# A change to a kernel

A Trainium2 kernel in raw Bass. Each change is traced through the code before it is run; then its result is given, and at the end why.

## The inputs

From the reference program:

~~~python
D_MODEL = 1024
BATCH = 1
SEQ = 512
DEPTH = 2
N_Q_HEADS = 8
N_KV_HEADS = 2
HEAD_DIM = 64
Q_GROUP = N_Q_HEADS // N_KV_HEADS
WINDOW = 128
BLOCK = 128
ROPE_THETA = 500000.0
ROT_DIM = HEAD_DIM // 4
ATTN_WIDTH = N_Q_HEADS * HEAD_DIM
KV_WIDTH = N_KV_HEADS * HEAD_DIM
NEG_INF = -1e30
CONV_WIDTH = D_MODEL // 2
CONV_K = 3
SSM_WIDTH = D_MODEL // 2
SSM_GROUP = 16
SSM_GROUPS = SSM_WIDTH // SSM_GROUP
SSM_STATE = 64
DT_MIN = 1e-3
DT_MAX = 1e-1
N_BRANCH = 3
GATE_WIDTH = N_BRANCH * D_MODEL
FFN_HIDDEN = -(-8 * D_MODEL // (3 * 256)) * 256
NORM_EPS = 1e-6
IN_SIZES = (ATTN_WIDTH, KV_WIDTH, KV_WIDTH, CONV_WIDTH, CONV_WIDTH, CONV_WIDTH, SSM_WIDTH, GATE_WIDTH)
IN_COLS = sum(IN_SIZES)
IN_SPLITS = tuple(int(v) for v in np.cumsum(IN_SIZES)[:-1])
DEPTH_2 = 1
V_DIM = 2 * HEAD_DIM
N_HEADS = D_MODEL // V_DIM
D_QK = 2 * N_HEADS * HEAD_DIM
D_V = N_HEADS * V_DIM
D_CONV = D_MODEL
CONV_WIDTH_2 = 31
D_FF = 4 * D_MODEL
N_BRANCH_2 = 2
N_MOD = 6
Q_BLOCK = 128
def setup_inputs(seed=0):
    out = dict(first_inputs(seed))
    for name, value in second_inputs(seed + 1).items():
        if name != "x":
            out[name + "_2"] = value
    return out
def setup_inputs(seed=0):
    import zlib
    import numpy as np
    out = dict(_drawn_inputs(seed))
    spreads = {}
    factors = {'ssm_a_re': 200.0,
     'lambda_q2_2': 8.0,
     'lambda_k2_2': 8.0,
     'b_gate': 4.754,
     'attn_sinks': 3.469,
     'ssm_a_im': 40.224,
     'ssm_b_re': 55.024,
     'ssm_b_im': 55.296,
     'ssm_c_re': 56.288,
     'ssm_c_im': 55.144,
     'ssm_log_dt': 44.096}
    for name, (base, spread) in spreads.items():
        noise = np.random.default_rng([zlib.crc32(name.encode()), seed]).standard_normal(out[name].shape)
        drawn = base * np.exp(spread * noise) if base else spread * noise
        out[name] = __import__('jax').numpy.asarray(drawn.astype(out[name].dtype))
    for name, factor in factors.items():
        out[name] = (out[name] * factor).astype(out[name].dtype)
    return out
~~~

## The kernel

This version passes the check below. Parts that the changes do not touch are left out, as marked.

~~~python
import concourse.bass as bass
from concourse import mybir
from contextlib import ExitStack, contextmanager
import itertools
import math
F32 = mybir.dt.float32
F32R = mybir.dt.float32r
ALU = mybir.AluOpType
ACT = mybir.ActivationFunctionType
AX = mybir.AxisListType
P = 128
T = 512
NB = T // P
D = 1024
KD = D // P
DEPTH = 2
# ... lines 17 to 24 left out
SSM_TILES = 4
STEP = 4
NC = T // STEP
# ... lines 28 to 36 left out
IN_U, IN_K, IN_V, IN_Q, IN_CB, IN_CC, IN_CX, IN_G = 2304, 512, 640, 0, 768, 1280, 1792, 2816
# ... lines 38 to 65 left out
    def __init__(self, eng, sem, reached=0):
        self.eng, self.sem, self.base, self.k = eng, sem, 0, reached
    def done(self, ins):
        ins.then_inc(self.sem, 1)
        self.k += 1
        self.eng.wait_ge(self.sem, self.base + self.k)
# ... lines 72 to 82 left out
def build(nc, d):
    with ExitStack() as top:
        stage = [""]
        def sb(stack, name, shape, dt=F32):
            return stack.enter_context(nc.sbuf_tensor("sb_" + stage[0] + name, shape, dt))
        all_sems = []
        def sem(name):
            s = top.enter_context(nc.semaphore(name))
            all_sems.append(s)
            return s
# ... lines 93 to 96 left out
        ident = sb(top, "ident", [P, P])
        band = sb(top, "band", [P, 2 * P])
        ones = sb(top, "ones", [P, 2])
# ... lines 100 to 106 left out
        (a_hi, a_hi_32), (a_lo, a_lo_32), (b_hi, b_hi_32), (b_lo, b_lo_32), (c_pair, c_pair_32) = (
            both_kinds(n) for n in ("a_hi", "a_lo", "b_hi", "b_lo", "c_pair"))
# ... lines 109 to 111 left out
        norm_gains = sb(top, "norm_gains", [P, 2, KD])
        ps = top.enter_context(nc.psum_tensor("ps", [P, 8, T], F32))
# ... lines 114 to 117 left out
        powers = sb(first_block, "powers", [P, 2, STEP - 1, DEPTH, 16])
# ... lines 119 to 133 left out
        scaled = sem("scaled")
        next_hi = sem("next_hi")
        next_square = sem("next_square")
# ... lines 137 to 143 left out
        spread = sem("spread")
# ... lines 145 to 150 stand in the diff
                assert nums == list(range(nums[0], nums[-1] + 1))
                nc.sync.sem_clear(range(nums[0], nums[-1] + 1))
        before = [0]
        def place(u, turn0):
            return (before[0] + u) % SLOTS, turn0 + (before[0] + u) // SLOTS
        def load_unit(sp, u, src, turn0=0):
# ... lines 157 to 163 left out
        def round_unit(act, u, turn0=0):
# ... lines 165 to 168 left out
            act.activation(w_hi[:, s, :], raw[:, s, :], ACT.Copy).then_inc(hi_done[s], 1)
# ... lines 170 to 176 left out
        def multiply_unit(pe, u, outs, rhs, first, last, turn0=0, only=None, ready=None, between=None,
# ... lines 178 to 182 left out
            for o, out in enumerate(outs):
# ... lines 184 to 187 left out
                for i, (hi, lo) in enumerate(rhs):
                    if ready is not None and o == 0:
                        ready(i)
                    at = i * n + o * P
# ... lines 192 to 205 left out
        def dve_add_squares(dve, steps, sq, before=0, turn=0):
# ... lines 207 to 238 left out
        def dve_rest(dve, steps, tiles, gain, h_hi, h_lo, sq, total=0):
# ... lines 240 to 252 left out
        LAM = [(powers[:, 0, i, :, :], powers[:, 1, i, :, :]) for i in range(STEP - 1)]
# ... lines 254 to 268 left out
        def act_keep_row(act, row):
            act.wait_ge(spread, 1)
            act.activation(row, ps[:, SPREAD_BANK, :], ACT.Copy).then_inc(row_kept, 1)
        def act_normed(act, tiles, src, h_hi):
            for kt in tiles:
                act.wait_ge(normed, kt + 1)
                act.activation(h_hi[:, kt, :], src[:, kt, :], ACT.Copy).then_inc(h_hi_done, 1)
# ... lines 276 to 284 left out
        SUM_BANK, SPREAD_BANK = 7, 6
# ... lines 286 to 310 left out
        at1 = {g: i for i, g in enumerate(G1)}
        KV_AT = at1[("kv", 0)]
        ATT_AT = at1[("co", 3)]
# ... lines 314 to 319 stand in the diff
        ANGLES_AT = {2: 0, 5: 1, 7: 2, 10: 3}
# ... lines 321 to 327 stand in the diff
        c_powers = sem("c_powers")
# ... lines 329 to 335 stand in the diff
        ssm_y_free = sem("ssm_y_free")
# ... lines 337 to 362 left out
        first_spread = sem("first_spread")
# ... lines 364 to 372 stand in the diff
        vt_done = sem("vt_done")
        conv_done = sem("conv_done")
# ... lines 375 to 377 left out
        parts = sem("parts")
        part_kept = sem("part_kept")
        glu_done = sem("glu_done")
        rope_sin = sem("rope_sin")
        tap_made = sem("tap_made")
        tap_summed = sem("tap_summed")
        half_w_done = sem("half_w_done")
# ... lines 385 to 391 stand in the diff
        x_renewed = sem("x_renewed")
# ... lines 393 to 439 left out
        def mixer1(l, loaded, rounded, following):
# ... lines 441 to 443 left out
            with ExitStack() as st:
                h_hi, h_lo = a_hi, a_lo
                s_hi, s_lo = c_pair[:, 0:4, :], c_pair[:, 4:8, :]
                ga, gs = b_hi_32, b_lo_32
                m = sb(st, "m", [P, KD, T])
                u = sb(st, "u", [P, 4, T])
                qkv = sb(st, "qkv", [P, 7 * T])
                trig = sb(st, "trig", [P, 2, 2 * T])
                bT = sb(st, "bT", [P, 2, 4, P])
                cT = sb(st, "cT", [P, 2, 4, P])
# ... lines 454 to 458 left out
                bias = biases[:, l, :]
# ... lines 460 to 465 left out
                q = qkv[:, 0:4 * T].rearrange("p (a t) -> p a t", a=4)
                k = qkv[:, 4 * T:6 * T].rearrange("p (a t) -> p a t", a=2)
                vtok = qkv[:, 6 * T:7 * T].rearrange("p (n c) -> p n c", n=NB)
                n_pow = STEP + 1
# ... lines 470 to 476 stand in the diff
                arg, argr = (ga[:, i:i + 2, :].rearrange("p a t -> p (a t)") for i in (4, 6))
                xo = gs[:, 0:2, :].rearrange("p r (j c) -> p r j c", j=4)
# ... lines 479 to 484 stand in the diff
                pt = trig[:, 1, :].rearrange("p (h b q) -> p h b q", h=4, b=2)
                def pcol(name, i, w=1):
                    return par[:, P1[name][0] + i:P1[name][0] + i + w]
# ... lines 488 to 494 left out
                with nc.Block(no_gpsimd_drain=True) as block:
                    @block.sync
                    def _(sp):
# ... lines 498 to 508 left out
                        for t, src in ((rot[:, :], d["const"][:, CONST["rot1"][0]:CONST["rot1"][1]]),
# ... lines 510 to 516 stand in the diff
                        for gi, (name, p) in enumerate(G1):
# ... lines 518 to 526 left out
                            else:
                                at = {"u": IN_U, "kv": IN_K, "q": IN_Q, "cc": IN_CC, "cx": IN_CX, "cb": IN_CB,
# ... lines 529 to 546 left out
                    def _(pe):
# ... lines 548 to 550 left out
                            pe.matmul(ps[:, 7 - i % 2, :], rot[:, :], src, start=True, stop=True).then_inc(c7_full, 1)
# ... lines 552 to 590 stand in the diff
                            for n in range(STEP):
                                pe.matmul(ps[:, 4, n * NC:T], lags[:, n, :], u[:, ct, 0:T - n * NC], start=n == 0, stop=False,
                                          skip_group_check=True)
                            for n in range(STEP):
# ... lines 595 to 612 left out
                        def probs(a):
# ... lines 614 to 617 left out
                            for hh in range(GROUP):
                                for b in range(0 if n else 1, 2):
                                    at = (hh * 2 + b) * P
# ... lines 621 to 634 left out
                        for gi, (name, p) in enumerate(G1):
# ... lines 636 to 668 left out
                            for i in range(n_u):
# ... lines 670 to 689 left out
                                if l and gi == 0 and i == 1:
                                    pe_sum(pe, ga, SUM_BANK, square_sum, 1)
                                if i == 0 and 1 <= a <= 8:
# ... lines 693 to 710 stand in the diff
                                pe.wait_ge(lags_done, SSM_TILES)
                                rotate(0, k[:, 0, :])
                                for n in range(NB):
                                    ins = pe.transpose(ps[:, 6, n * P:(n + 1) * P], vT[:, n * P:(n + 1) * P], ident[:, :])
# ... lines 715 to 721 left out
                    def _(act):
# ... lines 723 to 733 left out
                        def squared_x(tiles):
                            for kt in tiles:
                                out = ga[:, kt, :] if kt < 4 else ps[:, kt, :]
                                act.activation(out, x[:, kt, :], ACT.Square).then_inc(squares, 1)
# ... lines 738 to 763 left out
                        act.activation(trig[:, 0, 0:T].rearrange("p (n c) -> p n c", n=STEP),
                                       ps[:, SPREAD_BANK, :].rearrange("p (c n) -> p n c", n=STEP), ACT.Copy).then_inc(row_kept, 1)
# ... lines 766 to 774 left out
                        def angles(ct):
# ... lines 776 to 778 left out
                            args.done(act.activation(argr[:, :], argr[:, :], ACT.Identity, bias=bias[:, 26:27]))
                        def sines(ct):
                            act.wait_ge(frac_done, ct + 1)
                            if ct:
# ... lines 783 to 798 stand in the diff
                            act.wait_ge(s_max, 2 * a + 2)
# ... lines 800 to 807 left out
                        def pt_copy(a):
# ... lines 809 to 812 left out
                            act.activation(pt[:, :, b0:, :], src[:, :, b0:, :], ACT.Copy).then_inc(pt_done, 1)
# ... lines 814 to 820 left out
                        def prod_round(dst, src, scale, wait=True):
# ... lines 822 to 824 left out
                            act.activation(dst, src, ACT.Copy, scale=scale).then_inc(prod_hi, 1)
                        act.wait_ge(h_lo_done, len(rest) + KD)
                        for gi, (name, p) in enumerate(G1):
                            a = gi - ATT_AT
                            two = slice(2 * p, 2 * p + 2)
# ... lines 830 to 837 stand in the diff
                            prefetch(START1[gi] + 1 + AHEAD)
# ... lines 839 to 850 left out
                            if name == "ao" and p == 0:
                                multiplied(act, START1[at1[("gs", 3)]] + 1)
                                act.wait_ge(ys_done, 4)
                                prod_round(h_hi[:, 0:4, :], u[:, :, :], 0.5, wait=False)
# ... lines 855 to 860 stand in the diff
                                emptied(act, gi - 1)
                                act_next(act, range(2 * p - 2, 2 * p), next_gain, b_hi, [a_hi_32[:, 4, :]] + MS, lambda kt: None)
                            if name in ("q", "cc", "kv"):
                                full(act, gi)
                                if name == "kv":
                                    act.wait_ge(ssm_y, SSM_TILES)
                                    step.done(act.activation(k[:, 0, :], src[:, 0, :], ACT.Copy))
                                    act.activation(vT, src[:, 1, :], ACT.Copy).then_inc(done, 1)
                                else:
                                    if name == "cc" and p == 1:
                                        emptied(act, at1[("cx", 0)])
                                    act.activation(q[:, two, :] if name == "q" else cc, src, ACT.Copy).then_inc(done, 1)
                            elif name in ("gc", "ga", "gs"):
# ... lines 874 to 877 left out
                                if name == "ga" and p == 0:
                                    act.wait_ge(ssm_x, SSM_TILES)
                                if name == "gs" and p == 0:
                                    act.wait_ge(ssm_y, SSM_TILES)
# ... lines 882 to 884 left out
                                step.done(act.activation(dst[:, 0, :], src[:, 0, :], ACT.Tanh, scale=0.5,
                                                         bias=bias[:, b:b + 1]))
                                act.activation(dst[:, 1, :], src[:, 1, :], ACT.Tanh, scale=0.5,
                                               bias=bias[:, b + 1:b + 2]).then_inc(done, 1)
# ... lines 889 to 891 left out
                            elif name == "gl":
# ... lines 893 to 895 left out
                                act.activation(q[:, 0:2, :], src, ACT.Tanh, scale=0.5).then_inc(done, 1)
# ... lines 897 to 901 left out
                    def _(dve):
# ... lines 903 to 1038 left out
                        def c_matrices(ct):
                            if ct >= 2:
                                dve.wait_ge(ssm_y, ct - 1)
                            shape = [P, 4, n_pow, 32]
# ... lines 1043 to 1046 left out
                            w1, w2 = (scr[:, i * 2 * T:i * 2 * T + 4 * n_pow * 32].rearrange("p (j k h) -> p j k h", j=4, k=n_pow)
# ... lines 1048 to 1050 left out
                            step.done(tt(w2, c_im, g_im, ALU.mult))
                            step.done(tt(out[:, 0, :, :, :], w1, w2, ALU.subtract))
                            step.done(tt(w1, c_re, g_im, ALU.mult))
# ... lines 1054 to 1064 stand in the diff
                            step.done(tt(bpow[:, 0, :, :], w1, w2, ALU.subtract))
# ... lines 1066 to 1071 stand in the diff
                        pl = Count(dve, prod_lo)
                        def prod_rest(dst_lo, dst_hi, src, scale):
# ... lines 1074 to 1080 left out
                        def states(ct):
                            dve.wait_ge(trig_done, ct + 1)
                            dve.wait_ge(bu_full, ct + 1)
# ... lines 1084 to 1232 left out
        def ffn1(l, loaded, rounded, following):
# ... lines 1234 to 1249 left out
            with ExitStack() as st:
# ... lines 1251 to 1261 left out
                with nc.Block(no_gpsimd_drain=True) as block:
# ... lines 1263 to 1321 left out
                    def _(pe):
# ... lines 1323 to 1387 left out
                        pe.wait_ge(mod_read, 1)
# ... lines 1389 to 1394 stand in the diff
                        for n in range(rounded, SLOTS):
# ... lines 1396 to 1398 left out
                        act.wait_ge(ada_par, 32 if mixes else 64)
                        act.activation(c_col[:, 1, :], c_col[:, 0, :], ACT.Tanh, scale=0.5).then_inc(ada_th, 1)
                        def gate(c, u, turn0):
                            multiplied(act, u, turn0)
                            if isinstance(c, int) and c == 0:
                                act.wait_ge(scaled, 1)
# ... lines 1405 to 1416 left out
                        def both_squares(tiles):
                            for kt in tiles:
                                if kt < 4:
                                    act.wait_ge(down_free, 2 * last - 1)
# ... lines 1421 to 1428 stand in the diff
                        multiplied(act, 2)
# ... lines 1430 to 1440 left out
                        for n in range(ups):
# ... lines 1442 to 1444 left out
                            if n == ups - 1:
                                act.wait_ge(ada_parts, 1)
                                for part, bank in zip(of_parts, part_banks):
                                    act.activation(part, bank, ACT.Copy).then_inc(ada_kept, 1)
# ... lines 1449 to 1459 left out
                    def _(dve):
# ... lines 1461 to 1536 left out
                        for at, n in ((0, 16), (16, 8)):
                            there = l * (2 * ADA_BLOCKS) + at
                            dst, b, src = mod[:, there:there + n], b_ada[:, at:at + n], ps[:, 6, at:at + n]
# ... lines 1540 to 1556 stand in the diff
                                else:
# ... lines 1558 to 1566 stand in the diff
            down_at, up_at = (1, 3), (0, 2)
# ... lines 1568 to 1576 left out
            h_hi, h_lo, sq, sums = b_hi, b_lo, c_pair_32, a_hi_32
            hid_hi, hid_lo = hid[:, 0, :, :, :], hid[:, 1, :, :, :]
            th, act_in = pairs[:, 0, :, :], pairs[:, 1, :, :]
            scale = ffn_gains
# ... lines 1581 to 1782 left out
        at2 = {g: i for i, g in enumerate(G2)}
        COL2 = {"ua": 0, "ub": D, "q": 2 * D, "k": 3 * D, "v": 4 * D, "gc": 5 * D, "ga": 6 * D}
# ... lines 1785 to 1790 stand in the diff
        ITEMS2 = [(h, n) for h in range(HEADS2) for n in range(NB)]
# ... lines 1792 to 1807 left out
        def mixer2(st, loaded, rounded, following):
# ... lines 1809 to 1838 left out
            def sum_at(i):
                hd, n = ITEMS2[i]
                at = 4 * n + hd % 4
                return first_sums[hd // 4][:, at:at + 1]
            of_parts = [sq[:, 7, :], sq[:, 0, :], k[:, 0, :], k[:, 1, :]]
            tap_sum, tap_prod = gc[:, 4, :], [gc[:, 5 + m, :] for m in range(3)]
            half_w = pr[:, 1, 1, 256:256 + SIDE_TAPS * KD]
            def pcol(name, i=0, w=1):
                return par[:, P2[name][0] + i:P2[name][0] + i + w]
# ... lines 1848 to 1853 left out
            def sync(sp):
# ... lines 1855 to 1866 left out
                for gi in range(len(G2)):
# ... lines 1868 to 1871 left out
                    if gi == at2[("wo", 0)]:
                        sp.wait_ge(spilled, 16)
                        sp.wait_ge(s_full, len(ITEMS2))
                        sp.dma_start(q[:, :, :].rearrange("p k t -> p (k t)"), spill).then_inc(x_back, 16)
                for n in range(SLOTS):
                    load_unit(sp, UNITS2 + n, following(n))
            def gpsimd(pool):
                pool_steps, roped = Count(pool, pool_step), Count(pool, rope_done)
                summed = Count(pool, tap_summed)
                for un in range(UNITS2 + AHEAD):
                    if un == 0:
                        pool.wait_ge(mean_done, 1)
                        for cols, done in ((slice(NB, 2 * NB), rstd_done), (slice(0, NB), first_root)):
                            pool.tensor_tensor(rstd[:, cols], rstd[:, cols], neg_half[:, cols], ALU.pow)\
# ... lines 1886 to 1900 stand in the diff
# ... lines 1901 to 1915 left out
                for n in range(2):
                    root = rstd[:, NB * n:NB * n + NB]
                    pool.wait_ge(mean_done, 5 + n)
                    pool.tensor_tensor(root, root, neg_half[:, 0:NB], ALU.pow).then_inc(rstd_done, 1)
                pool.wait_ge(x_back, 16)
                for kt in range(KD):
# ... lines 1922 to 1930 left out
                    if kt < ON_POOL[0]:
# ... lines 1932 to 1941 stand in the diff
# ... lines 1942 to 1979 left out
                def sum_parts(src, tiles, bank):
# ... lines 1981 to 1984 left out
                    ins.then_inc(parts, 1)
# ... lines 1986 to 2109 left out
            def scalar(act):
# ... lines 2111 to 2124 left out
                def exps(i):
# ... lines 2126 to 2130 left out
                    for c in range(2):
                        ed.done(act.activation(pr[:, i % 2, c, 0:w], ps[:, 4 + c, 0:w], ACT.Exp,
                                               bias=stat[i % 2][:, 2 + c:3 + c],
                                               accum_out=stat[i % 2][:, 5:6] if c else sum_at(i)))
                def pt_copy(i):
# ... lines 2136 to 2138 left out
                    act.activation(pt[:, i % 2, 0:w], ps[:, 6, 0:w], ACT.Copy).then_inc(pt_done, 1)
# ... lines 2140 to 2148 left out
                def prod_round(dst, src, scale):
                    n_prod[0] += 1
                    act.wait_ge(prod_ready, n_prod[0])
                    act.activation(dst, src, ACT.Copy, scale=scale).then_inc(prod_hi, 1)
                for gi, (name, p) in enumerate(G2):
# ... lines 2154 to 2165 left out
                    tap_half = gi - CONV_AT
                    if 0 <= tap_half < 2 * KD:
                        kt = tap_half // 2
# ... lines 2169 to 2181 stand in the diff
                            act.activation(sq[:, kt, :], conv[:, kt, :], ACT.Square).then_inc(squares, 1)
                    for half in range(HALVES):
                        if (gi, half) in KEEP_AT:
# ... lines 2185 to 2187 left out
                            act.wait_ge(parts, n + 1)
                            act.activation(of_parts[n], ps[:, bank, :], ACT.Copy).then_inc(part_kept, 1)
# ... lines 2190 to 2200 left out
                        for hd in HEADS_AT.get((gi, half), []):
                            act.wait_ge(clipped, hd + 1)
# ... lines 2203 to 2205 left out
                    if name == "wo" and p == 3:
                        act.wait_ge(xy_done, 7)
                        act.activation(conv[:, 6, :], src[:, 0, :], ACT.Square).then_inc(squares, 1)
                        step.done(act.activation(att[:, 6, :], src[:, 0, :], ACT.Identity, scale=gain_post[:, 6:7], bias=0.0))
                    full(act, gi)
                    if name == "ua":
                        if p:
                            act.wait_ge(glu_done, p)
                        act.activation(glu_a, src, ACT.Copy).then_inc(done, 1)
                    elif name == "ub":
                        act.activation(glu_b, src, ACT.Tanh, scale=0.5).then_inc(done, 1)
                    elif name in ("q", "k"):
                        if name == "q" and p == 0:
                            act.wait_ge(glu_done, 4)
                        if name == "q":
                            act.activation(q[:, two, :], src, ACT.Copy, scale=HD ** -0.5).then_inc(done, 1)
                        else:
                            act.activation(k[:, two, :], src, ACT.Copy).then_inc(done, 1)
                    elif name == "v":
                        if p == 2:
                            act.wait_ge(conv_done, 2 * KD)
# ... lines 2227 to 2271 left out
            def vector(dve):
# ... lines 2273 to 2280 left out
                first, second = rstd[:, 0:NB], rstd[:, NB:2 * NB]
# ... lines 2282 to 2315 left out
                step.done(stt(x_squares, ps[:, SUM_BANK, NB:2 * NB], 1.0 / D, first, ALU.mult, ALU.mult))
                step.done(tt(x_squares, x_squares, first, ALU.mult))
                cd = Count(dve, conv_done)
# ... lines 2319 to 2325 stand in the diff
                        if j == 0:
                            step.done(ts(acc, src, w, None, ALU.mult))
                        else:
# ... lines 2329 to 2335 stand in the diff
                def maxima(i):
# ... lines 2337 to 2607 left out
        half = rot // 2
# ... lines 2609 to 2624 left out
def _lay_out(v):
# ... lines 2626 to 2636 left out
    bT = np.zeros((DEPTH, 4, 2, 16, 2, 4, 2, 64), np.float32)
    cT = np.zeros((DEPTH, 2, 64, 2, 4, 4, 2, 16), np.float32)
    bS = np.zeros((DEPTH, 2, 64, 2, 4, 4, 2, 16), np.float32)
    for n, (bn, cn) in enumerate((("ssm_b_re", "ssm_c_re"), ("ssm_b_im", "ssm_c_im"))):
        b = f[bn].reshape(DEPTH, 4, 4, 2, 64, 16)
        c = f[cn].reshape(DEPTH, 4, 4, 2, 16, 64)
        for g in range(2):
# ... lines 2644 to 2649 stand in the diff
        _cols(f["norm_final"]), _cols(s2["c"]), _cols(s2["b_ada"]), _cols(s2["pre_norm1"]), _cols(s2["post_norm1"]),
        _cols(s2["conv_b"]), _cols(s2["conv_ln_g"]), _cols(s2["conv_ln_b"]),
        _cols(s2["conv_b_out"]), _cols(s2["head_norm"]), _cols(s2["pre_norm2"]), _cols(s2["post_norm2"]),
# ... lines 2653 to 2659 stand in the diff
        ins[n] = f[n]
# ... lines 2661 to 2678 left out
~~~

## The check

Each version is built for the chip and then run in the instruction-level simulator with its race detector on. The run must end, and the outputs must be finite and agree with the reference within bounds. A version can fail by a data race, a semaphore race, a deadlock, NaN or inf, wrong values, a read of memory that it has not written, or a refusal by the build. The simulator fills memory that was never written with NaN and refuses most reads of bytes that still belong to an earlier tile.

## Change 1, to the kernel above

~~~diff
--- before.py
+++ after.py
@@ -145,6 +145,8 @@
         normed = sem("normed")
         h_hi_done = sem("h_hi_done")
         h_lo_done = sem("h_lo_done")
+        square_weights = a_lo_32[:, 0, 0:32 * KD].rearrange("p (k m) -> p k m", k=KD)
+        square_picks, squares_kept = a_lo_32[:, 2, 0:2], a_lo_32[:, 1, :]
         def phase_end(*sets):
             for sems in sets:
                 nums = sorted(s.num for s in sems)
@@ -314,6 +316,8 @@
         MATRICES_AT = {3: 0, 5: 1, 7: 2, 9: 3}
         INPUTS_AT = {4: 0, 6: 1, 8: 2, 11: 3}
         MID_OUTPUTS_AT = {6: 0, 8: 1, 13: 3}
+        U_SPREAD_AT = {2: (0, 1, 2), 10: (3, )}
+        B_LOADED_AT = {5: 1, 7: 2, 9: 3}
         END_OUTPUTS_AT = {10: 2}
         C_POWERS_AT = {4: 1, 6: 2, 8: 3}
         B_POWERS_AT = {4: 0, 6: 1, 8: 2, 10: 3}
@@ -321,7 +325,8 @@
         SINES_AT = {3: 0, 6: 1, 8: 2, 11: 3}
         SINES_AT_0 = 3
         STATES_AT = {5: 0, 7: 1, 9: 2, 12: 3}
-        LAGS_AT = {5: 0, 7: 1, 9: 2, 11: 3}
+        LAGS_AT = {4: 0, 6: 1, 8: 2, 11: 3}
+        LAG_BANK = 5
         GELU_AT = {6: 0, 8: 1, 11: 2, 13: 3}
         ITEMS = [(n, g) for n in range(NB) for g in range(NKV)]
         lag_full = sem("lag_full")
@@ -329,7 +334,7 @@
         b_powers = sem("b_powers")
         lags_done = sem("lags_done")
         turns_done = sem("turns_done")
-        bu_half = sem("bu_half")
+        spread_full = sem("spread_full")
         bu_full = sem("bu_full")
         ssm_x = sem("ssm_x")
         ssm_y = sem("ssm_y")
@@ -364,9 +369,9 @@
         x_scaled = sem("x_scaled")
         pair_scaled = sem("pair_scaled")
         spilled = sem("spilled")
-        clipped = sem("clipped")
+        clipped = steps_laid = sem("clipped_steps_laid")
         rstd_kept = sem("rstd_kept")
-        x_back = sem("x_back")
+        x_back = b_loaded = sem("x_back_b_loaded")
         heads_done = sem("heads_done")
         exps_done = sem("exps_done")
         vt_full = sem("vt_full")
@@ -385,7 +390,7 @@
         rope_done = sem("rope_done")
         pool_step = sem("pool_step")
         first_tile = sem("first_tile")
-        xy_done = sem("xy_done")
+        xy_done = u_spread = sem("xy_done_u_spread")
         sums_added = sem("sums_added")
         row_copied = sem("row_copied")
         y_scaled = sem("y_scaled")
@@ -470,7 +475,8 @@
                 cl_w = 2 * 4 * n_pow * 32
                 cpow = [qkv[:, b * cl_w:(b + 1) * cl_w].rearrange("p (r j k h) -> p r j k h", r=2, j=4, k=n_pow)
                         for b in range(2)]
-                bpow = qkv[:, 2 * cl_w:2 * cl_w + 2 * (STEP - 1) * P].rearrange("p (r q x) -> p r q x", r=2, q=STEP - 1)
+                bpow = qkv[:, 2 * cl_w:2 * cl_w + 8 * P].rearrange("p (r j x) -> p r j x", r=2, j=4)
+                by_step = sb(st, "by_step", [P, 2, 16, STEP])
                 scr = ga[:, 0:4, :].rearrange("p a t -> p (a t)")
                 cross = scr[:, 0:2 * T].rearrange("p (r j c) -> p r j c", r=2, j=4)
                 v1, v2 = ga[:, 2, :], ga[:, 3, :]
@@ -479,6 +485,7 @@
                 lags = gs[:, 2, :].rearrange("p (d x) -> p d x", d=STEP)
                 yn = gs[:, 3, :]
                 gconv, vT, yw = gs[:, 4:6, :], gs[:, 6, :], gs[:, 7, :]
+                u_steps = [gs[:, 4 + min(ct, 2), :] for ct in range(SSM_TILES)]
                 bS = trig[:, 1, :].rearrange("p (r x) -> p r x", r=2)
                 sines_t = trig[:, 0, :].rearrange("p (f j c) -> p f j c", f=2, j=4)
                 sc = trig[:, 0, :].rearrange("p (h k) -> p h k", h=4)
@@ -510,7 +517,7 @@
                                        (trow[:, :], d["const"][:, CONST["t"][0]:CONST["t"][0] + NC]),
                                        (cos_t, d["const"][:, CONST["cos1"][0]:CONST["cos1"][1]]),
                                        (sin_t[:, :], d["const"][:, CONST["sin1"][0]:CONST["sin1"][1]]),
-                                       (bT[:, :, :, :], d["bT"][l, :, :, :, :]), (cT[:, :, :, :], d["cT"][l, :, :, :, :]),
+                                       (bT[:, :, :, :], d["bT"][l, 0, :, :, :, :]), (cT[:, :, :, :], d["cT"][l, :, :, :, :]),
                                        (bS, d["bS"][l, :, :, :])):
                             sp.dma_start(t, src).then_inc(small_in, 16)
                         win = d["w_in"]
@@ -552,39 +559,33 @@
                         def matrices(ct):
                             if ct:
                                 pe.wait_ge(b_powers, ct)
-                                pe.wait_ge(lags_done, ct)
+                            pe.wait_ge(steps_laid, 2 * ct + 2)
                             for part in range(2):
-                                for n in range(STEP - 1):
-                                    for j in range(4):
-                                        s = 4 * ct + j
-                                        pe.matmul(ps[32 * j:32 * j + 32, 6 + part, n * P:(n + 1) * P],
-                                                  LAM[STEP - 2 - n][part][:, l, s:s + 1].to_broadcast([P, 32]), ident[:, :],
-                                                  start=True, stop=True)
+                                for j in range(4):
+                                    ins = pe.matmul(ps[:, 6 + part, j * P:(j + 1) * P], bpow[:, part, j, :], ident[:, :],
+                                                    start=True, stop=True)
+                            ins.then_inc(spread_full, 1)
+                        def lag_matrices(ct):
                             pe.wait_ge(c_powers, ct + 1)
                             for j in range(4):
-                                r = slice(32 * j, 32 * j + 32)
                                 for part in range(2):
-                                    ins = pe.matmul(ps[r, 6, (STEP - 1) * P:STEP * P],
+                                    ins = pe.matmul(ps[32 * j:32 * j + 32, LAG_BANK, 0:P],
                                                     bS[:, part, ct * P + 32 * j:ct * P + 32 * j + 32],
                                                     cpow[ct % 2][:, part, j, 0:STEP, :],
                                                     start=part == 0, stop=part == 1)
                             ins.then_inc(lag_full, 1)
                         def inputs(ct):
                             pe.wait_ge(b_powers, ct + 1)
+                            pe.wait_ge(u_spread, 16 * 4 * max(3, ct + 1))
+                            pe.wait_ge(lags_done, ct + 1)
                             if ct:
                                 pe.wait_ge(ssm_y_free, ct)
-                            for half in range(2):
-                                if half:
-                                    pe.wait_ge(bu_half, ct + 1)
+                            for j in range(4):
                                 for part in range(2):
-                                    for n in range(STEP):
-                                        for j in (half, half + 2):
-                                            r = slice(32 * j, 32 * j + 32)
-                                            w = bT[r, part, ct, :] if n == STEP - 1 else bpow[r, part, n, :]
-                                            at = 256 * half + P * part
-                                            ins = pe.matmul(ps[:, 4 + j // 2, at:at + P], w, u[r, ct, n * NC:(n + 1) * NC],
-                                                            start=n == 0, stop=n == STEP - 1)
-                                ins.then_inc(bu_full if half else bu_half, 1)
+                                    at = 256 * (j % 2) + P * part
+                                    ins = pe.matmul(ps[:, 4 + j // 2, at:at + P], bpow[:, part, j, :],
+                                                    u_steps[ct][:, j * NC:(j + 1) * NC], start=True, stop=True)
+                            ins.then_inc(bu_full, 1)
                         def outputs(ct):
                             pe.wait_ge(ssm_x, ct + 1)
                             pe.wait_ge(lags_done, ct + 1)
@@ -693,18 +694,21 @@
                                     values(a - 1)
                                 if i == 0 and gi in MID_OUTPUTS_AT:
                                     outputs(MID_OUTPUTS_AT[gi])
+                                    if MID_OUTPUTS_AT[gi] + 1 < SSM_TILES:
+                                        lag_matrices(MID_OUTPUTS_AT[gi] + 1)
                             if gi in INPUTS_AT:
-                                if INPUTS_AT[gi] == 0:
-                                    pe.wait_ge(scaled, 2)
                                 inputs(INPUTS_AT[gi])
                             if gi in END_OUTPUTS_AT:
                                 outputs(END_OUTPUTS_AT[gi])
+                                lag_matrices(END_OUTPUTS_AT[gi] + 1)
                             if gi in MATRICES_AT:
                                 if MATRICES_AT[gi] == 0:
                                     pe.wait_ge(small_in, 7 * 16)
                                     if l == 0:
                                         pe.wait_ge(par_dve, 3)
                                 matrices(MATRICES_AT[gi])
+                                if MATRICES_AT[gi] == 0:
+                                    lag_matrices(0)
                             if gi == KV_AT + 2:
                                 emptied(pe, KV_AT)
                                 pe.wait_ge(b_powers, SSM_TILES)
@@ -783,16 +787,34 @@
                                 act.wait_ge(ssm_x, ct)
                             trigs.done(act.activation(trig[:, 0, :], arg[:, :], ACT.Sin, scale=-TURN))
                         def keep_lags(ct):
-                            act.wait_ge(b_powers, ct + 1)
+                            act.wait_ge(lag_full, ct + 1)
                             if ct:
                                 act.wait_ge(ssm_y, ct)
                             for j in range(4):
                                 r = slice(32 * j, 32 * j + 32)
-                                ins = act.activation(lags[r, :, r], ps[r, 6, (STEP - 1) * P:STEP * P].rearrange("p (d h) -> p d h", d=STEP),
+                                ins = act.activation(lags[r, :, r], ps[r, LAG_BANK, 0:P].rearrange("p (d h) -> p d h", d=STEP),
                                                      ACT.Copy)
                                 if j < 3:
                                     step.done(ins)
                             ins.then_inc(lags_done, 1)
+                        def spread_u(ct):
+                            act.wait_ge(scaled, ct // 2 + 1)
+                            if ct == 3:
+                                act.wait_ge(bu_full, 3)
+                            for j in range(4):
+                                act.dma_start(u_steps[ct][:, j * NC:(j + 1) * NC], u[32 * j:32 * j + 32, ct, :])                                    .then_inc(u_spread, 16)
+                        def lay_steps(ct):
+                            if ct:
+                                act.wait_ge(bu_full, ct)
+                            else:
+                                act.wait_ge(c_powers, 1)
+                            for part in range(2):
+                                step_powers = by_step[:, part, 4 * ct:4 * ct + 4, :].unsqueeze(2)
+                                act.activation(bpow[:, part, :, :].rearrange("p j (h n) -> p j h n", n=STEP),
+                                               step_powers.to_broadcast([P, 4, 32, STEP]), ACT.Copy).then_inc(steps_laid, 1)
+                        def load_b(ct):
+                            act.wait_ge(b_powers, ct)
+                            act.dma_start(bT[:, :, :, :], d["bT"][l, ct, :, :, :, :]).then_inc(b_loaded, 16)
                         def exps(a):
                             n, g = ITEMS[a]
                             lo = 0 if n else P
@@ -830,8 +852,12 @@
                             done = acc_free[gi % 2]
                             if 1 <= a <= 8:
                                 pt_copy(a - 1)
-                            if gi in LAGS_AT:
-                                keep_lags(LAGS_AT[gi])
+                            for ct in U_SPREAD_AT.get(gi, ()):
+                                spread_u(ct)
+                            if gi in MATRICES_AT:
+                                lay_steps(MATRICES_AT[gi])
+                            if gi in B_LOADED_AT:
+                                load_b(B_LOADED_AT[gi])
                             if gi - 1 in GELU_AT:
                                 act.wait_ge(gelu_in, GELU_AT[gi - 1] + 1)
                                 act.activation(yw, yw, ACT.Tanh, scale=math.sqrt(2 / math.pi)).then_inc(gelu_th, 1)
@@ -855,6 +881,8 @@
                             if name not in HALF:
                                 prefetch(START1[gi] + 2 + AHEAD)
                             src = banks(gi)
+                            if gi in LAGS_AT:
+                                keep_lags(LAGS_AT[gi])
                             if name == "mx" and p:
                                 if p == 1:
                                     full(act, at1[("so", 3)])
@@ -1054,11 +1082,12 @@
                             step.done(tt(w2, c_im, g_re, ALU.mult))
                             cp.done(stt(out[:, 1, :, :, :], w1, -1.0, w2, ALU.mult, ALU.subtract))
                         def b_matrices(ct):
-                            dve.wait_ge(lag_full, ct + 1)
-                            shape = [P, STEP - 1, P]
-                            b_re, b_im = (bT[:, r, ct, :].unsqueeze(1).to_broadcast(shape) for r in range(2))
-                            l_re, l_im = (ps[:, 6 + r, 0:(STEP - 1) * P].rearrange("p (n x) -> p n x", n=STEP - 1) for r in range(2))
-                            w1, w2 = (scr[:, i * 2 * T:i * 2 * T + (STEP - 1) * P].rearrange("p (n x) -> p n x", n=STEP - 1)
+                            dve.wait_ge(spread_full, ct + 1)
+                            if ct:
+                                dve.wait_ge(b_loaded, 16 * ct)
+                            b_re, b_im = (bT[:, r, :, :] for r in range(2))
+                            l_re, l_im = (ps[:, 6 + r, :].rearrange("p (j x) -> p j x", j=4) for r in range(2))
+                            w1, w2 = (scr[:, i * 2 * T:i * 2 * T + T].rearrange("p (j x) -> p j x", j=4)
                                       for i in range(2))
                             step.done(tt(w1, l_re, b_re, ALU.mult))
                             step.done(tt(w2, l_im, b_im, ALU.mult))
@@ -1066,6 +1095,10 @@
                             step.done(tt(w1, l_im, b_re, ALU.mult))
                             step.done(tt(w2, l_re, b_im, ALU.mult))
                             bp.done(tt(bpow[:, 1, :, :], w1, w2, ALU.add))
+                        for n in range(STEP - 1):
+                            step.done(dve.tensor_copy(by_step[:, :, :, n], powers[:, :, STEP - 2 - n, l, :]))
+                        step.done(dve.memset(by_step[:, 0, :, STEP - 1], 1.0))
+                        step.done(dve.memset(by_step[:, 1, :, STEP - 1], 0.0))
                         c_matrices(0)
                         n_prod = [0]
                         pr = Count(dve, prod_ready)
@@ -1389,6 +1422,13 @@
                         go_down(last - 1, last_u + ups + 2, 0, 1, (last - 1) % 2, bank=LAST_DOWN_BANK, stop=False)
                         go_down(last, last_u + ups + 3, 0, 1, last % 2, bank=LAST_DOWN_BANK, start=False,
                                 tile_done=None if mixes else down_tile)
+                        if not mixes:
+                            for kt in range(KD):
+                                pe.wait_ge(next_square, kt + 1)
+                                g = slice(32 * (kt % 4), 32 * (kt % 4) + 32)
+                                ins = pe.matmul(ps[g, 0, :], square_weights[:, kt, :], a_hi_32[:, kt, :], start=kt < 4,
+                                                stop=kt >= 4)
+                            ins.then_inc(parts, 1)
                     @block.scalar
                     def _(act):
                         act_rest(act, rest, gain, h_hi, sq, lambda kt: act.wait_ge(x_ready, rest.index(kt) + 1))
@@ -1421,8 +1461,9 @@
                                 else:
                                     act.wait_ge(tile_added, kt - 3)
                                 act.activation(a_hi_32[:, kt, :], x[:, kt, :], ACT.Square).then_inc(next_square, 1)
-                                act.activation(a_lo_32[:, kt, :], x[:, kt, :], ACT.Square, scale=norm_gains[:, 0, kt:kt + 1])\
-                                    .then_inc(next_square, 1)
+                            if KD - 1 in tiles:
+                                act.wait_ge(parts, 1)
+                                act.activation(squares_kept, ps[:, 0, :], ACT.Copy).then_inc(part_kept, 1)
                         act_keep_row(act, row[:, :])
                         gate(0, 1, 0)
                         round_unit(act, SLOTS)
@@ -1540,17 +1581,17 @@
                             (step if at == 0 else Count(dve, mod_read)).done(
                                 tt(dst.rearrange("p (g m) -> p g m", m=NB), src.rearrange("p (m g) -> p g m", m=NB),
                                    b.rearrange("p (g m) -> p g m", m=NB), ALU.add))
+                        if not mixes:
+                            gain_f = norm_gains[:, 0, :]
+                            step.done(dve.memset(square_weights[:, :, :], 1.0))
+                            step.done(tt(square_weights[:, :, 1], gain_f, gain_f, ALU.mult))
+                            step.done(dve.tensor_reduce(square_picks, ident[:, :].rearrange("p (j c) -> p c j", c=32)[:, 0:2, :],
+                                                        AX.X, ALU.add))
                         multiplied(dve, last_u + ups + 1)
                         df.done(tt(x[:, 0:4, :], x[:, 0:4, :], ps[:, 0:4, :], ALU.add))
                         if mixes:
                             dve_next(dve, step, range(4), next_gain, a_hi, a_lo, [b_hi_32[:, kt, :] for kt in range(4)])
                         else:
-                            def add_squares(kt):
-                                for n, sums in enumerate((a_hi_32, a_lo_32)):
-                                    dve.wait_ge(next_square, 2 * kt + n + 1)
-                                    step.done(tt(sums[:, 0, :], sums[:, 0, :], sums[:, kt, :], ALU.add))
-                            for kt in range(1, 4):
-                                add_squares(kt)
                             for kt in range(4, KD):
                                 if kt < KD - 1:
                                     dve.wait_ge(down_tile, kt - 3)
@@ -1558,9 +1599,6 @@
                                     multiplied(dve, total - 1)
                                 Count(dve, tile_added, kt - 4).done(
                                     tt(x[:, kt, :], x[:, kt, :], ps[:, LAST_DOWN_BANK + kt - 4, :], ALU.add))
-                                if kt > 4:
-                                    add_squares(kt - 1)
-                            add_squares(KD - 1)
                 phase_end(ffn_sems)
         def ffn2(loaded, rounded, hid, pairs):
             chunks, ups, per = CHUNKS2, 2, 4
@@ -1785,6 +1823,14 @@
         CONV_AT = 2
         SIDE_TAPS = 6
         FIRST_SIDE = TAPS - SIDE_TAPS
+        ROTATED_FROM = 4
+        def side_taps(half):
+            kt = half // 2
+            return range(3, SIDE_TAPS) if half % 2 else range(1 if kt >= ROTATED_FROM else 0, 3)
+        def taps_made(half):
+            return sum(len(side_taps(h)) for h in range(half))
+        def taps_summed(half):
+            return taps_made(half) - (half + 1) // 2
         TAP_BANK = 5
         FIRST_BANK = 4
         LN_AT = 18
@@ -1886,15 +1932,15 @@
                                 .then_inc(done, 1)
                     half = (un - 1) // 2 - CONV_AT
                     if un % 2 == 0 and 0 <= half < 2 * KD:
-                        for m in range(3):
-                            if half % 2 == 0 and m == 0:
-                                if half:
-                                    pool.wait_ge(conv_done, half)
+                        if half and half % 2 == 0:
+                            pool.wait_ge(conv_done, half)
+                        for n, j in enumerate(side_taps(half)):
+                            if half % 2 == 0 and n == 0:
                                 continue
-                            pool.wait_ge(tap_made, 3 * half + m + 1)
-                            first = half % 2 == 0 and m == 1
-                            summed.done(pool.tensor_tensor(tap_sum, tap_prod[0] if first else tap_sum, tap_prod[m],
-                                                           ALU.add))
+                            pool.wait_ge(tap_made, taps_made(half) + n + 1)
+                            first = half % 2 == 0 and n == 1
+                            summed.done(pool.tensor_tensor(tap_sum, tap_prod[(j - 1) % 3] if first else tap_sum,
+                                                           tap_prod[j % 3], ALU.add))
                     if un % 2 == 1 and 11 <= un // 2 <= 18:
                         i = un // 2 - 11
                         dst = (q if i < 4 else k)[:, 2 * (i % 4):2 * (i % 4) + 2, :]
@@ -1932,10 +1978,9 @@
                         pool.wait_ge(y_scaled, kt + 1)
                     pool.tensor_tensor(x[:, kt, :], x[:, kt, :], q[:, kt, :], ALU.add).then_inc(x_renewed, 1)
             def tensor(pe):
-                for v, sums in enumerate((a_hi_32, a_lo_32)):
-                    for n in range(NB):
-                        ins = pe.matmul(ps[:, SUM_BANK, NB * v + n:NB * v + n + 1], sums[:, 0, n * P:(n + 1) * P],
-                                        ones[:, 0:1], start=True, stop=True)
+                for n in range(NB):
+                    ins = pe.matmul(ps[:, SUM_BANK, n:n + NB + 1:NB], squares_kept[:, n * P:(n + 1) * P], square_picks,
+                                    start=True, stop=True)
                 ins.then_inc(sums_done, 1)
                 pe_spread(pe, rstd[:, NB:2 * NB], SPREAD_BANK, rstd_done, 0)
                 h = [(h_hi[:, i, :], h_lo[:, i, :]) for i in range(KD)]
@@ -2169,13 +2214,12 @@
                         act.wait_ge(glu_done, kt // 2 + 1)
                         act.wait_ge(half_w_done, 1)
                         if tap_half:
-                            act.wait_ge(tap_summed, 5 * (tap_half // 2) + 2 * (tap_half % 2))
-                        for m in range(3):
-                            j = 3 * (tap_half % 2) + m
+                            act.wait_ge(tap_summed, taps_summed(tap_half))
+                        for j in side_taps(tap_half):
                             w = half_w[:, KD * j + kt:KD * j + kt + 1]
                             src = u[:, kt, FIRST_SIDE + j:FIRST_SIDE + j + T]
-                            bias = pcol("conv_b", kt) if j == 0 else 0.0
-                            act.activation(tap_prod[m], src, ACT.Identity, scale=w, bias=bias).then_inc(tap_made, 1)
+                            bias = pcol("conv_b", kt) if j == side_taps(2 * kt)[0] else 0.0
+                            act.activation(tap_prod[j % 3], src, ACT.Identity, scale=w, bias=bias).then_inc(tap_made, 1)
                     if gi == LN_AT + 1:
                         for kt in range(KD):
                             act.wait_ge(centred, kt + 1)
@@ -2319,7 +2363,7 @@
                 def taps(half):
                     kt = half // 2
                     acc = ps[:, TAP_BANK, :]
-                    first, last = (0, 13) if half % 2 == 0 else (13, FIRST_SIDE)
+                    first, last = (0, 13) if half % 2 == 0 else (13, FIRST_SIDE + side_taps(2 * kt)[0])
                     for j in range(first, last):
                         w = taps_w[:, KD * j + kt:KD * j + kt + 1]
                         src = u[:, kt, j:j + T]
@@ -2329,7 +2373,7 @@
                             ins = stt(acc, src, w, acc, ALU.mult, ALU.add)
                             (cd if j == 12 else step).done(ins)
                     if half % 2:
-                        dve.wait_ge(tap_summed, 5 * (kt + 1))
+                        dve.wait_ge(tap_summed, taps_summed(2 * kt + 2))
                         cd.done(stt(conv[:, kt, :], acc, 0.5, tap_sum, ALU.mult, ALU.add))
                 sm = Count(dve, s_max)
                 rdy = Count(dve, p_ready)
@@ -2644,6 +2688,8 @@
             bT[:, :, g, :, n, :, g, :] = b[:, :, :, g].transpose(0, 2, 4, 1, 3)
             cT[:, g, :, n, :, :, g, :] = c[:, :, :, g].transpose(0, 4, 1, 2, 3)
             bS[:, g, :, n, :, :, g, :] = b[:, :, :, g].transpose(0, 3, 1, 2, 4)
+    b_steps = np.broadcast_to(bT.reshape(DEPTH, 4, 32, 2, SSM_TILES, P).transpose(0, 4, 2, 3, 1, 5)[:, :, :, None],
+                              (DEPTH, SSM_TILES, 32, STEP, 2, 4, P))
     s2 = {n[:-2]: a[0] for n, a in f.items() if n.endswith("_2")}
     lambdas = np.concatenate([s2[n] for n in ("lambda_q1", "lambda_k1", "lambda_q2", "lambda_k2")])
     par2 = np.concatenate([
@@ -2653,7 +2699,7 @@
         _cols(s2["conv_w"]),
         np.broadcast_to(lambdas, (P, 256))], axis=1)
     ins = {"xT": f["x"][0].T, "par1": np.stack(par1), "par2": par2, "const": _consts(),
-           "bT": bT.reshape(DEPTH, P, 2, 4, P), "cT": cT.reshape(DEPTH, P, 2, 4, P),
+           "bT": b_steps.reshape(DEPTH, SSM_TILES, P, 2, 4, P), "cT": cT.reshape(DEPTH, P, 2, 4, P),
            "bS": bS.reshape(DEPTH, P, 2, 4 * P),
            "gains": np.concatenate([_cols(f[n][l]) for n in ("norm_mix", "norm_ffn") for l in range(DEPTH)], axis=1)}
     for n in ("w_in", "w_attn_o", "w_conv_o", "w_ssm_glu", "w_ssm_o", "w_mix_o", "w_ffn_in", "w_ffn_out"):
~~~

### Trace

1. Hunks in order.
- `square_weights`, `square_picks`, `squares_kept` are named in rows 0, 2, 1 of `a_lo_32`.
- Schedule tables are added; `LAGS_AT` moves; `LAG_BANK = 5`.
- `bu_half` becomes `spread_full`. `steps_laid`, `b_loaded`, `u_spread` share `clipped`, `x_back`, `xy_done`.
- `bpow` grows to 8*P; `by_step` is new; `u_steps` lies in `gs` rows 4, 5, 6, 6.
- `bT` is loaded one ct at a time.
- PE: `matrices` (banks 6, 7), `lag_matrices` (bank 5), `inputs` (banks 4, 5).
- ACT: `spread_u`, `lay_steps`, `load_b`, a moved `keep_lags`. DVE: `b_matrices`, `by_step` fills.
- ffn1 sums squares on PE in bank 0.
- mixer2: a strided sum and a tap moved to DVE for kt >= 4.
- Host: `b_steps`.

2. Does the host layout match the operands? `bT.reshape(DEPTH, 4, 32, 2, SSM_TILES, P)` has axes (j, h, part, ct, state). `transpose(0, 4, 2, 3, 1, 5)` gives (ct, h, part, j, state), and STEP enters at axis 3, so partition = 4h+n. `lay_steps` writes column h*4+n of `bpow[:, part, j]` from `by_step[..., n]`, which holds power 3-n, with 1 and 0 at n = 3. The matmul with `ident` puts (h n) on partitions and the state on columns. `b_matrices` multiplies [P,4,128] by [P,4,128], one operand in PSUM and one in SBUF. The old code used `LAM[STEP - 2 - n]` at n and plain `bT` at n = 3, which is the same set of factors.

3. Does the spread of u produce that partition order? The source `u[32j:32j+32, ct, :]` is [32,512] with columns n*128+c. The destination is [128,128]. In flat order h*512+n*128+c lands at partition 4h+n, column c, as needed. The shapes differ with 16384 elements each, and dim 0 is the partition on both sides, so the warning against partition steps in a later dim is not met as written. The Trainium skill does not say whether the builder wants equal shapes; some risk of a refusal stays.

4. Are the DMA counts exact? At gi 2, twelve DMAs give 192; `inputs(0..2)` wait 64*3 = 192, the total of all issued. ct 3 gives 256, again the total. As the Trainium skill says under DMA, only the full increment shows that data landed; both thresholds are totals. `b_loaded` waits are 16, 32, 48. Load ct+1 waits `b_powers` ct+1, after the DVE wait on load ct, so one load is in flight at a time.

5. Lifetime of `bpow`. It is laid (ACT), read by PE, overwritten by DVE, then read by `inputs`. `steps_laid` 2, 4, 6, 8 match `2 * ct + 2`; DVE waits `spread_full` ct+1; PE waits `b_powers` ct+1; the next lay waits `bu_full` ct. For ct 0, `c_powers` 1 follows the `by_step` fills in DVE order, each closed by `step.done`. In columns, cl_w = 1280, so it runs 2560 to 3584, the exact end of `qkv`. It covers k[:,1] and vtok; ACT reaches its k write behind `ssm_y` SSM_TILES, after every `inputs`.

6. Can bank 5 be hit twice? `lag_matrices(ct+1)` follows `outputs(ct)`, which waits `ssm_x` ct+1, so the states of ct are made. `keep_lags` waits `lag_full`, and `inputs(ct)` waits `lags_done` ct+1 before writing bank 5. For ct 0, bank 5 may hold initial squares; `matrices(0)` waits `steps_laid`, issued on ACT after waiting `scaled` 2, itself past the row scaling. That closes the first trip. The groups run start then stop per quadrant.

7. Is there a cycle? Trip gi 4: lag 0 came at gi 3; ACT keeps it at gi 4; `inputs(0)` ends PE's gi 4. Trip gi 6: `outputs(0)`, then lag 1 (`c_powers` 2 from gi 4), kept at gi 6, then `inputs(1)`. Trip gi 10: `outputs(2)`, lag 3 (`c_powers` 4 from gi 8), kept at 11, `inputs(3)` at 11. `lay_steps(1)` at 5 needs `bu_full` 1 from 4. `c_matrices(2)` at 6 waits `ssm_y` 1 from PE's gi 6. Each edge points back or to an earlier place in the same gi.

8. cpow and lags reuse. `c_matrices(2)` refills cpow[0] after `ssm_y` 1; lag 0 and `outputs(0)` precede that on PE. `c_matrices(3)` after `ssm_y` 2 likewise covers lag 1. `keep_lags(ct)` rewrites lags after `ssm_y` ct.

9. `gs` row 6 is refilled for ct 3 after `bu_full` 3, when `inputs(2)` has read it; `vT` comes after `ssm_y` 4. Rows 4 and 5 are `gconv`; its writers and the order of G1 are left out, so the printed lines do not settle that neighbour.

10. ffn1. `square_weights` is written by DVE before the last `df.done`; ACT's `down_free` wait precedes `next_square` 1, which PE awaits. So the weights are complete when PE reads them, and bank 0 has been drained. `norm_gains` is now read earlier by DVE, but ACT waited `ada_par` 64 before `ada_th`, upstream of the modulation sums DVE has just used. Eight matmuls fill four quadrants, kt and kt+4 each with start then stop. Whether an earlier user of `a_lo` is still live is left out; the modulation reads come first.

11. Values: column 0 weighs by 1, column 1 by gain squared, and `square_picks` is 1 where p%32 equals c. The output slice n:n+5:4 is columns n and n+4, as before. The old `add_squares` waits up to 16 are removed together with the increments of the `a_lo_32` squares; `next_square` now ends at 8 and PE waits 8.

12. Taps. For kt 0, made counts are 3 and 6, summed 2 and 5. At half 8 made is 24, summed 20; half 9: 26 and 21; half 10: 29 and 24; half 16: 44 and 36. Pool for kt 4 adds products 1 and 2 at j = 2, waiting 24+2. DVE runs to j = 25 for kt >= 4, and the bias sits on j = 1. Every tap is counted once.

13. Shared semaphores. `steps_laid`, `u_spread`, `b_loaded` count from zero in both layers, and `clipped`, `x_back`, `xy_done` again in mixer2. This needs a `phase_end` between these uses to clear them. The sets passed to it are left out, so this is the main open place, not a shown fault.

14. Weighing: no printed line breaks. Open are the clearing of the shared semaphores, the `gconv` rows, an earlier user of `a_lo` and the DMA's unequal shapes. The riskiest new access is the lag write in bank 5, closed by `pe.wait_ge(lags_done, ct + 1)` in `inputs` and the `ssm_x` wait in `outputs`. The forecast is a pass, with a semaphore race the next likeliest.

Verdict before the run: it passes the check (chance of passing: 72 in 100).

### Result

The version passed the check.

## Why change 1 passed

A near version failed with a semaphore race:

~~~text
SemaphoreRace: PE (I-734) waits for semaphore $207 xy_done_u_spread >= 64, which can be met by Activation (I-2768) (incremented it to 16), Activation (I-2769) (incremented it to 32), Activation (I-2770) (incremented it to 48), Activation (I-2771) (incremented it to 64) and also by Activation (I-2778) (incremented it to 144), Activation (I-2779) (incremented it to 160), Activation (I-2780) (incremented it to 176), Activation (I-2781) (incremented it to 192): on hardware the wait may pass after either.
~~~

From that version to this one:

~~~diff
--- before.py
+++ after.py
@@ -577,5 +577,5 @@
                         def inputs(ct):
                             pe.wait_ge(b_powers, ct + 1)
-                            pe.wait_ge(u_spread, 16 * 4 * (ct + 1))
+                            pe.wait_ge(u_spread, 16 * 4 * max(3, ct + 1))
                             pe.wait_ge(lags_done, ct + 1)
                             if ct:
~~~

It could most easily have broken in `pe.wait_ge(u_spread, 16 * 4 * max(3, ct + 1))`. At gi 2, `U_SPREAD_AT` makes Activation issue twelve DMAs on one semaphore: three tiles, four DMAs each, 16 per DMA. They may all be in flight at once. The line makes `inputs(0)`, `inputs(1)` and `inputs(2)` all wait for 192, the full sum of the twelve. The remaining four start only after `act.wait_ge(bu_full, 3)`, which follows those three waits on PE, so 192 needs every one of the twelve. `inputs(3)` waits for 256, again the whole sum.

The near version waited for `16 * 4 * (ct + 1)`, so 64 at ct 0. The message says that 64 could be met by I-2768 to I-2771 (16 to 64) and also by I-2778 to I-2781 (144 to 192); by the order of issue the latter are likely the four DMAs of tile 2. PE could then read a `u_steps` tile that had not landed. The message states the rule, and the Trainium skill's DMA page agrees: DMAs need not complete in issue order, and increments from several in flight on one semaphore can satisfy a lower count. Such harm on a chip is not run.

The trace in hindsight. Step 4 decided it: it found that 192 is the total of all twelve DMAs issued and 256 the total of sixteen, and rested on the rule that only the full increment shows that data landed. Step 9 adds the gate `bu_full` 3, which keeps the last four DMAs out of the first count.

The recounted values agree, among them 192 and 256, columns 2560 to 3584, and taps 24, 26, 29, 44 with sums 20, 21, 24, 36.

The pass settles, for the checker, step 3's unequal DMA shapes, step 9's `gconv` rows, step 10's earlier users of `a_lo`, and step 13's clearing of shared semaphores. Steps 9, 10 and 13 rested on left-out lines.

To carry over. When a change issues several DMAs at once on one semaphore, check that each wait counts every increment on it, except those ordered after the wait or after the increments that the wait counts.
